# A change to a kernel

A Trainium2 kernel in Tile. Each change is traced through the code before it is run; then its result is given, and at the end why.

## The inputs

From the reference program:

~~~python
D_MODEL = 2048
BATCH = 1
SEQ = 256
DEPTH = 1
GLA_HEADS = 4
GLA_DK = D_MODEL // 16
GLA_DV = D_MODEL // 8
GLA_GATE_RANK = 16
GLA_GATE_TAU = 16.0
GLA_CHUNK = 64
CONV_WIDTH = 4
NSA_HEADS = 8
NSA_KV_HEADS = 2
NSA_GROUP = NSA_HEADS // NSA_KV_HEADS
NSA_HEAD_DIM = 128
CMP_BLOCK = 32
CMP_STRIDE = 16
CMP_HIDDEN = 128
SEL_BLOCK = 64
SEL_TOPK = 16
WINDOW = 512
Q_BLOCK = 128
D_FF = -(-8 * D_MODEL // (3 * 256)) * 256
EPS = 1e-6
NEG = -1e30
GLA_QK = GLA_HEADS * GLA_DK
GLA_VW = GLA_HEADS * GLA_DV
GLA_QKV = 2 * GLA_QK + GLA_VW
NSA_QW = NSA_HEADS * NSA_HEAD_DIM
NSA_KVW = NSA_KV_HEADS * NSA_HEAD_DIM
MIX_WIDTH = GLA_VW + NSA_QW
PROJ_SIZES = (GLA_QKV, GLA_GATE_RANK, GLA_VW, NSA_QW, NSA_KVW, NSA_KVW, NSA_KVW, NSA_KVW, NSA_KVW, NSA_KVW, 3 * NSA_HEADS)
PROJ_WIDTH = sum(PROJ_SIZES)
kernel_name = 'hybrid_gla_nsa_block'
_drawn_inputs = setup_inputs
def setup_inputs(seed: int = 0) -> dict:
    key = jax.random.key(seed)
    ks = jax.random.split(key, 22)
    def dense(k, shape, fan_in):
        return jax.random.normal(k, shape, jnp.float32) * fan_in ** -0.5
    def gain(k, d):
        return 1.0 + 0.02 * jax.random.normal(k, (DEPTH, d), jnp.float32)
    dh = NSA_HEAD_DIM
    return {
        'x': jax.random.normal(ks[0], (BATCH, SEQ, D_MODEL), jnp.float32),
        'attn_norm_g': gain(ks[1], D_MODEL),
        'w_in': dense(ks[2], (DEPTH, D_MODEL, PROJ_WIDTH), D_MODEL),
        'gla_conv_w': dense(ks[3], (DEPTH, CONV_WIDTH, GLA_QKV), CONV_WIDTH),
        'gla_gate_w2': dense(ks[4], (DEPTH, GLA_GATE_RANK, GLA_QK), GLA_GATE_RANK),
        'gla_gate_b': 0.02 * jax.random.normal(ks[5], (DEPTH, GLA_QK), jnp.float32),
        'gla_norm_g': gain(ks[6], GLA_DV),
        'nsa_q_norm_g': gain(ks[7], dh),
        'nsa_kc_norm_g': gain(ks[8], dh),
        'nsa_ks_norm_g': gain(ks[9], dh),
        'nsa_kw_norm_g': gain(ks[10], dh),
        'cmp_k_pos': 0.1 * jax.random.normal(ks[11], (DEPTH, CMP_BLOCK, dh), jnp.float32),
        'cmp_k_w1': dense(ks[12], (DEPTH, CMP_BLOCK * dh, CMP_HIDDEN), CMP_BLOCK * dh),
        'cmp_k_w2': dense(ks[13], (DEPTH, CMP_HIDDEN, dh), CMP_HIDDEN),
        'cmp_v_pos': 0.1 * jax.random.normal(ks[14], (DEPTH, CMP_BLOCK, dh), jnp.float32),
        'cmp_v_w1': dense(ks[15], (DEPTH, CMP_BLOCK * dh, CMP_HIDDEN), CMP_BLOCK * dh),
        'cmp_v_w2': dense(ks[16], (DEPTH, CMP_HIDDEN, dh), CMP_HIDDEN),
        'w_out': dense(ks[17], (DEPTH, MIX_WIDTH, D_MODEL), MIX_WIDTH),
        'ffn_norm_g': gain(ks[18], D_MODEL),
        'w_gate': dense(ks[19], (DEPTH, D_MODEL, D_FF), D_MODEL),
        'w_up': dense(ks[20], (DEPTH, D_MODEL, D_FF), D_MODEL),
        'w_down': dense(ks[21], (DEPTH, D_FF, D_MODEL), D_FF),
    }
def setup_inputs(seed=0):
    import zlib
    import numpy as np
    out = dict(_drawn_inputs(seed))
    spreads = {}
    factors = {'attn_norm_g': 4.508,
     'gla_gate_w2': 4.034,
     'gla_gate_b': 187.674,
     'gla_norm_g': 6.426,
     'nsa_q_norm_g': 8.0,
     'nsa_kc_norm_g': 200.0,
     'nsa_ks_norm_g': 8.0,
     'nsa_kw_norm_g': 8.0,
     'cmp_k_pos': 8.0,
     'ffn_norm_g': 13.061,
     'cmp_v_pos': 8.0}
    for name, (base, spread) in spreads.items():
        noise = np.random.default_rng([zlib.crc32(name.encode()), seed]).standard_normal(out[name].shape)
        drawn = base * np.exp(spread * noise) if base else spread * noise
        out[name] = __import__('jax').numpy.asarray(drawn.astype(out[name].dtype))
    for name, factor in factors.items():
        out[name] = (out[name] * factor).astype(out[name].dtype)
    return out
~~~

## The kernel

This version passes the check below. Parts that the changes do not touch are left out, as marked.

~~~python
from contextlib import ExitStack, nullcontext
import concourse.bass as bass
import concourse.tile as tile
from concourse import mybir
from concourse._compat import with_exitstack
from concourse.masks import make_identity
F32 = mybir.dt.float32
F32R = mybir.dt.float32r
BF16 = mybir.dt.bfloat16
AF = mybir.ActivationFunctionType
ALU = mybir.AluOpType
AX = mybir.AxisListType
P = 128
S = 256
NT = S // P
D = 2048
KT = D // P
DFF = 5632
FB = 512
NFB = DFF // FB
EPS = 1e-6
NEG = -1e30
ISQ = 128.0 ** -0.5
NCMP = 15
TAU = 16.0
WARM = (3, 2, 1)
LINE = 256
LEVELS = (0, 1, 2, 4, 8, 16, 32, 64)
NLEV = len(LEVELS)
C_LR, C_GO, C_NQ, C_KC, C_KS, C_KW, C_NG = 2048, 2064, 3088, 4112, 4624, 5136, 5648
@with_exitstack
def kernel_body(
    ctx: ExitStack, tc: tile.TileContext, x, attn_norm_g, w_in, conv_w, gate_w2, gate_b, gla_norm_g,
    q_g, kc_g, ks_g, kw_g, k_pos, k_w1, k_w2, v_pos, v_w1, v_w2, w_out, ffn_norm_g, w_gate, w_up, w_down,
    out,
):
    nc = tc.nc
    act, mm = nc.scalar.activation, nc.tensor.matmul
    TT, TS, STT = nc.vector.tensor_tensor, nc.vector.tensor_scalar, nc.vector.scalar_tensor_tensor
    kp = ctx.enter_context(tc.tile_pool(name="kp", bufs=1))
    gp = ctx.enter_context(tc.tile_pool(name="gp", bufs=1))
    pp = ctx.enter_context(tc.tile_pool(name="pp", bufs=8, space=bass.MemoryType.PSUM))
    wp = tc.alloc_tile_pool(name="wp", bufs=2)
    sp = tc.alloc_tile_pool(name="sp", bufs=1)
    cp = tc.alloc_tile_pool(name="cp", bufs=1)
    n_tiles = [0]
    def slot(pool, tag, bufs, align=None):
        def f(shape, dt=F32):
            n_tiles[0] += 1
            return pool.tile([P] + list(shape), dt, tag=tag, bufs=bufs, name=f"{tag}_{n_tiles[0]}", align_bytes=align)
        return f
    g4, g2, g1, small = slot(gp, "g4", 24, LINE), slot(sp, "g2", 13), slot(sp, "g1", 7), slot(sp, "sm", 12)
    def bank():
        n_tiles[0] += 1
        return pp.tile([P, 512], F32, tag="bank", name=f"bank_{n_tiles[0]}")
    def behind(op):
        return tc.issue_after(op.ins) if op is not None else nullcontext()
    def f32(t):
        return t.bitcast(F32)
    urgent, later = [], []
    def side():
        for queue in (urgent, later):
            while queue:
                try:
                    next(queue[0])
                    return
                except StopIteration:
                    queue.pop(0)
    def drain(queue):
        while queue:
            for _ in queue.pop(0):
                pass
    def drive(mains, pace):
        credit = 0.0
        for m in mains:
            for units in m:
                credit += units
                while credit >= pace:
                    side()
                    credit -= pace
    last = {}
    def weight(tag, nk, w, bufs, dt=F32R):
        n_tiles[0] += 1
        if tag == "raw":
            t = wp.tile([P, 4 * 536], dt, tag=tag, bufs=bufs, name=f"{tag}_{n_tiles[0]}")
            return t[:, :nk * w].rearrange("p (k w) -> p k w", w=w)
        line = LINE // 4
        t = wp.tile([P, 2, 9 * line], dt, tag=tag, bufs=bufs, name=f"{tag}_{n_tiles[0]}", align_bytes=LINE)
        return t[:, :nk, :w]
    def load(src, nk, w):
        r = weight("raw", nk, w, 3, F32)
        last["dma"] = nc.sync.dma_start(r, src)
        return r
    def split(r, nk, w, k0=0, fine=False):
        res = []
        for k in range(k0, nk, 2):
            h, o = weight("hi", 2, w, 4), weight("lo", 2, w, 4)
            for i, n in ((0, 1), (1, 1)) if fine else ((0, 2),):
                act(h[:, i:i + n], r[:, k + i:k + i + n], AF.Copy)
                TT(o[:, i:i + n], r[:, k + i:k + i + n], f32(h[:, i:i + n]), ALU.subtract)
            res += [(h[:, 0], o[:, 0]), (h[:, 1], o[:, 1])]
        return res
    def fetch(mat, k0, nk, c0, w):
        return load(mat[k0 * P:(k0 + nk) * P, c0:c0 + w].rearrange("(k p) w -> p k w", p=P), nk, w)
    xv = x.rearrange("(t p) d -> p t d", p=P)
    NQ = 4
    def load_x(q):
        xt = g4([NT, 512])
        nc.sync.dma_start(xt, xv[:, :, q * 512:(q + 1) * 512])
        return xt
    def small_loads():
        nc.sync.dma_start(rows[0:16, :], ffn_norm_g.rearrange("o (c p) -> (o c) p", p=P))
        for i, a in enumerate((q_g, kc_g, ks_g, kw_g)):
            nc.sync.dma_start(rows[16 + i:17 + i, :], a)
        nc.sync.dma_start(rows2[0:64, :], conv_w.rearrange("o i (c p) -> (o i c) p", p=P))
        nc.sync.dma_start(rows2[64:96, :], k_pos[0])
        nc.sync.dma_start(rows2[96:128, :], v_pos[0])
        nc.sync.dma_start(w2b[0:16, :], gate_w2[0])
        nc.sync.dma_start(w2b[16:17, :], gate_b)
        nc.sync.dma_start(gng, gla_norm_g.to_broadcast([P, 256]))
        nc.sync.dma_start(cw2[:, 0, :], k_w2[0])
        nc.sync.dma_start(cw2[:, 1, :], v_w2[0])
    wi = w_in[0]
    W0 = 528
    rows0, rows, rows2 = g1([P]), g1([P]), g1([P])
    w2b = cp.tile([17, 512], F32, name="w2b")
    gng = cp.tile([P, 256], F32, name="gng")
    cw2 = cp.tile([P, 2, P], F32, name="cw2")
    nc.sync.dma_start(rows0[0:16, :], attn_norm_g.rearrange("o (c p) -> (o c) p", p=P))
    x_sb, first = [g4([NT, 512])], [weight("raw", 4, W0, 3, F32)]
    for c in range(2):
        k = slice(2 * c, 2 * c + 2)
        nc.sync.dma_start(x_sb[0][:, :, c * 256:(c + 1) * 256], xv[:, :, c * 256:(c + 1) * 256])
        nc.sync.dma_start(first[0][:, k], wi[2 * c * P:(2 * c + 2) * P, C_LR:C_LR + W0].rearrange("(k p) w -> p k w", p=P))
    x_sb.append(load_x(1))
    first.append(fetch(wi, 4, 4, C_LR, W0))
    x_sb += [load_x(2), load_x(3)]
    warm = g1([2, P])
    nc.vector.memset(warm, 0.0)
    act(g1([P]), warm[:, 0, :], AF.Silu)
    wb = bank()
    def warm_up(n):
        for _ in range(n):
            mm(wb[:, :256], warm[:, 0, :], warm, start=True, stop=True)
    warm_up(WARM[0])
    ident = kp.tile([P, P], F32, name="ident")
    make_identity(nc, ident)
    mhalf = kp.tile([P, 16], F32, name="mhalf")
    nc.gpsimd.memset(mhalf, -0.5)
    def transpose(o, i, n=P):
        return nc.tensor.transpose(o, i, ident[:n, :n])
    def rsqrt_(o, i):
        nc.gpsimd.tensor_tensor(o, i, mhalf[:i.shape[0], :i.shape[1]], ALU.pow)
    cols = kp.tile([P, 164], F32, name="cols")
    pc = bank()
    have_rows = transpose(pc[:, 0:16], rows0[:16, :], 16)
    have_cols = nc.vector.tensor_copy(cols[:, 0:16], pc[:, 0:16])
# ... lines 158 to 160 left out
    kgain = cp.tile([P, 3], F32, name="kgain")
    def cols_rest():
        for _ in range(8):
            yield
        with behind(last["dma"]):
            small_loads()
        for _ in range(20):
            yield
        pc = bank()
        transpose(pc[:, 0:P], rows2)
        transpose(pc[:, P:P + 20], rows[:20, :], 20)
        nc.vector.tensor_copy(cols[:, 36:164], pc[:, 0:P])
        nc.vector.tensor_copy(cols[:, 16:36], pc[:, P:P + 20])
        TS(kgain, gains[:, 1:4], gains[:, 0:1], None, ALU.mult)
    def flip(src, q, gcol, hi, lo):
        for pair in range(2):
            p = bank()
            for j in range(2):
                k = 2 * pair + j
                for t in range(NT):
                    last["t"] = transpose(p[:, j * S + t * P:j * S + (t + 1) * P], src[:, t, k * P:(k + 1) * P])
                yield
            for part in range(2):
                for j in range(2):
                    k = 2 * pair + j
                    g, v = gcol[:, 4 * q + k:4 * q + k + 1], p[:, j * S:(j + 1) * S]
                    if part == 0:
                        last["a"] = act(hi[:, k, :], v, AF.Copy, scale=g)
                    else:
                        STT(lo[:, k, :], v, g, f32(hi[:, k, :]), ALU.mult, ALU.subtract)
    def squares(src, q, ss):
        for t in range(NT):
            junk = g2([512])
            act(junk, src[:, t, :], AF.Square, accum_out=ss[:, t, q:q + 1])
    def rms(out, ss):
        ms = small([NT])
        nc.vector.tensor_reduce(ms, ss, AX.X, ALU.add)
        TS(ms, ms, 1.0 / D, EPS, ALU.mult, ALU.add)
        rsqrt_(out, ms)
    def chunk(banks, xh, xl, ws, first_, end, parts=((0, 512),), t_first=False):
        order = [(k, t) for k in range(4) for t in range(NT)]
        if t_first:
            order.sort(key=lambda kt: kt[1])
        for k, t in order:
            wh, wl = ws[k]
            for i, (a, m) in enumerate(((xh, wh), (xh, wl), (xl, wh))):
                for (off, w), bk in zip(parts, banks):
                    last["mm"] = mm(
                        bk[t], a[:, k, t * P:(t + 1) * P], m[:, off:off + w],
                        start=(first_ and k == 0 and i == 0), stop=(end and k == 3 and i == 2))
                yield 2
    n_h, n_l = [], []
    def proj(c0, evac, parts=((0, 512),), start=None):
        w = parts[-1][0] + parts[-1][1]
        banks = [[bank()[:, :pw] for _ in range(NT)] for _, pw in parts]
        ws = start(0) if start else None
        for q in range(NQ):
            if not start:
                ws = split(fetch(wi, 4 * q, 4, c0, w), 4, w)
            for i, u in enumerate(chunk(banks, n_h[q], n_l[q], ws, q == 0, q == 3, parts)):
                yield u
                if start and i == 6 and q < 3:
                    with behind(last["mm"] if q == 0 else None):
                        nxt = start(q + 1)
            if start and q < 3:
                ws = nxt
        evac(banks)
    ssx = cp.tile([P, NT, NQ], F32, name="ssx")
    rx = cp.tile([P, NT], F32, name="rx")
    rx2 = cp.tile([P, NT], F32, name="rx2")
    def first_chunk(q):
        hi, lo = g4([4, S], F32R), g4([4, S], F32R)
# ... lines 233 to 244 left out
        for _ in turn:
# ... lines 246 to 257 left out
    lrT = cp.tile([17, S], F32, name="lrT")
    nc.gpsimd.memset(lrT, 1.0)
    gout = [g4([NT, 512]) for _ in range(2)]
    def ev_go(b):
        def f(banks):
            if b == 0:
                lr = small([NT, 16])
                for t in range(NT):
                    TS(lr[:, t, :], banks[0][t][:, 0:16], rx[:, t:t + 1], None, ALU.mult)
            for t in range(NT):
                at = 0
                for bk in banks:
                    src = bk[t][:, 16:] if b == 0 and at == 0 else bk[t]
                    n = src.shape[1]
                    act(gout[b][:, t, at:at + n], src, AF.Silu, scale=rx[:, t:t + 1])
                    at += n
            if b == 0:
                later.append(gla_gate(lr))
        return f
    lmask = cp.tile([P, NLEV, P], F32, name="lmask")
    cneg = cp.tile([P, 2, P], BF16, name="cneg")
    identb = cp.tile([P, P], BF16, name="identb")
    mneg = cp.tile([P, NT, NCMP], F32, name="mneg")
    mone = cp.tile([P, NT, NCMP], F32, name="mone")
    def affine(ap, pattern, base, cm, fill=0.0):
        nc.gpsimd.affine_select(
            out=ap, in_=ap, pattern=pattern, compare_op=ALU.is_ge, fill=fill, base=base, channel_multiplier=cm)
    def constants():
        nc.gpsimd.memset(lmask, ISQ)
        for li, l in enumerate(LEVELS):
            if l == 0:
                affine(lmask[:, li, :], [[-1, P]], 0, 1)
                affine(lmask[:, li, :], [[1, P]], 0, -1)
                continue
            nb = P // (2 * l)
            v = lmask[:, li, :].rearrange("p (b h i) -> p b h i", h=2, i=l)
            nc.gpsimd.memset(v[:, :, 0, :], 0.0)
            affine(v[:, :, 1, :], [[-2 * l, nb], [0, l]], 0, 1)
            affine(v[:, :, 1, :], [[2 * l, nb], [0, l]], l - 1, -1)
        cnegf = g1([2, P])
        nc.gpsimd.memset(cnegf, 0.0)
        affine(cnegf, [[0, 2], [-1, P]], 0, 1, NEG)
        nc.vector.tensor_copy(cneg, cnegf)
        nc.vector.tensor_copy(identb, ident)
        nc.gpsimd.memset(mneg, 0.0)
        affine(mneg, [[P, NT], [-16, NCMP]], -31, 1, NEG)
        nc.gpsimd.memset(mone, 1.0)
        affine(mone, [[P, NT], [-16, NCMP]], -31, 1, 0.0)
# ... lines 306 to 309 left out
        for _ in range(20):
# ... lines 311 to 315 left out
        for _ in range(24):
# ... lines 317 to 328 left out
        for _ in range(4):
# ... lines 330 to 336 left out
    v_sb = [g4([1024]) for _ in range(NT)]
    def turn_pair(src, pair):
        p = bank()
        for j in range(2):
            for t in range(NT):
                c = (2 * pair + j) * P
                transpose(p[:, j * S + t * P:j * S + (t + 1) * P], src[:, t, c:c + P])
            yield
        return p.rearrange("p (j s) -> p j s", j=2)
    def scaled(banks):
        u = g4([NT, 512])
        for t in range(NT):
            act(u[:, t, :], banks[0][t], AF.Copy, scale=rx[:, t:t + 1])
        return u
    def conv(u, ct, dst):
        for _ in range(8):
            yield
        for pair in range(2):
            ps = yield from turn_pair(u, pair)
            y = g2([2, S])
            for c in range(2):
                ch = ct + 2 * pair + c
                TS(y[:, c, :], ps[:, c, :], cw[:, 3, ch:ch + 1], None, ALU.mult)
                for i in range(1, 4):
                    STT(y[:, c, i:], ps[:, c, :S - i], cw[:, 3 - i, ch:ch + 1], y[:, c, i:], ALU.mult, ALU.add)
            yield from dst(pair, y)
    def ev_conv(ct, dst):
        def f(banks):
            urgent.append(conv(scaled(banks), ct, dst))
        return f
    def to_qk(dst):
        def f(pair, y):
            act(dst[:, 2 * pair:2 * pair + 2, :], y, AF.Silu)
            yield
        return f
    def to_v(b):
        def f(pair, y):
            act(y, y, AF.Silu)
            c0 = (4 * b + 2 * pair) * P
            for _ in range(10):
                yield
            p = bank()
            for t in range(NT):
                for c in range(2):
                    transpose(p[:, t * S + c * P:t * S + (c + 1) * P], y[:, c, t * P:(t + 1) * P])
                yield
            for t in range(NT):
                nc.scalar.copy(v_sb[t][:, c0:c0 + 2 * P], p[:, t * S:(t + 1) * S])
# ... lines 385 to 389 left out
        def cut(a, l):
            return a.rearrange("p h (n r i) -> p (h n) r i", r=2, i=l)
# ... lines 392 to 459 left out
    def gla_turn(h, y):
        for _ in range(20):
            yield
        if h % 2 == 0:
            m_h[h // 2], m_l[h // 2] = g4([4, S], F32R), g4([4, S], F32R)
        p = bank()
        for j in range(2):
            for t in range(NT):
                transpose(p[:, j * S + t * P:j * S + (t + 1) * P], y[:, t, j * P:(j + 1) * P])
            yield
        put_mix(h // 2, slice(2 * (h % 2), 2 * (h % 2) + 2), slice(0, S), p.rearrange("p (j s) -> p j s", j=2))
    def in_parts(hi, lo, ps):
        act(hi, ps, AF.Copy)
        TT(lo, ps, f32(hi), ALU.subtract)
    def put_mix(i, js, ts, ps):
        in_parts(m_h[i][:, js, ts], m_l[i][:, js, ts], ps)
    def gla_mix():
# ... lines 477 to 490 left out
        for _ in range(7):
# ... lines 492 to 494 left out
    def ev_kc(banks):
        urgent.append(turn_kc(scaled(banks)))
    def turn_kc(u):
        for _ in range(8):
            yield
        st["uT"] = g4([2, 2, S])
        for pair in range(2):
            ps = yield from turn_pair(u, pair)
            nc.scalar.copy(st["uT"][:, pair], ps)
        later.insert(1 if later else 0, compress())
    def ev_kv(br):
        def f(banks):
            if br == 0:
                for name, shape in (("kh", [2, 2, S]), ("kl", [2, 2, S]), ("vh", [2, NT, S]), ("vl", [2, NT, S])):
                    st[name] = g4(shape, F32R)
            if br == 1:
                gate = st["gate"] = cp.tile([P, NT, 24], F32, name="gate")
            for t in range(NT):
                pv = banks[1][t][:, :S]
                vh = st["vh"][:, br, t, :]
                act(vh, pv, AF.Copy, scale=rx[:, t:t + 1])
                STT(st["vl"][:, br, t, :], pv, rx[:, t:t + 1], f32(vh), ALU.mult, ALU.subtract)
                key_norm(br, t, banks[0][t])
                if br == 1:
                    gt = small([24])
                    TS(gt, banks[1][t][:, S:], rx[:, t:t + 1], -1.0, ALU.mult, ALU.mult)
                    TS(gt, gt, 80.0, None, ALU.min)
                    act(gt, gt, AF.Exp)
                    TS(gt, gt, 1.0, None, ALU.add)
                    nc.vector.reciprocal(gate[:, t, :], gt)
# ... lines 525 to 539 left out
    def key_turn(br, t, kk):
        for _ in range(12):
            yield
        p = bank()
        for h in range(2):
            transpose(p[:, h * P:(h + 1) * P], kk[:, h, :])
        yield
        g, pv = kgain[:, 1 + br:2 + br], p[:, :S].rearrange("p (h s) -> p h s", h=2)
        kh, kl = (st[name][:, br, :, t * P:(t + 1) * P] for name in ("kh", "kl"))
        act(kh, pv, AF.Copy, scale=g)
        STT(kl, pv, g, f32(kh), ALU.mult, ALU.subtract)
    kcm = cp.tile([P, 2 * NCMP], F32, name="kcm")
    vcm = [cp.tile([NCMP, 2, P], F32R, name=f"vcm{i}") for i in range(2)]
    N2 = 2 * NCMP
    def compress():
        uT = st["uT"]
        for w, w1 in enumerate((k_w1, v_w1)):
# ... lines 557 to 575 left out
            for _ in range(6):
                yield
            pt = bank()
            transpose(pt[:, :P], hs)
            hid = g1([32])
            nc.vector.tensor_reduce(hid, pt[:, :P].rearrange("p (g m) -> p m g", g=4), AX.X, ALU.add)
            act(hid, hid, AF.Silu)
            for _ in range(5):
                yield
            pk = bank()
            if w == 0:
                mm(pk[:N2, :P], hid[:, :N2], cw2[:, 0, :], start=True, stop=True)
                ss = small([1])
                junk = g1([P])
                act(junk[:N2], pk[:N2, :P], AF.Square, accum_out=ss[:N2])
                TS(ss[:N2], ss[:N2], 1.0 / 128, EPS, ALU.mult, ALU.add)
                rk = small([1])
                rsqrt_(rk[:N2], ss[:N2])
                kk = g1([P])
                TS(kk[:N2], pk[:N2, :P], rk[:N2], None, ALU.mult)
                for _ in range(25):
                    yield
                pt = bank()
                transpose(pt[:, :N2], kk[:N2, :], N2)
                TS(kcm, pt[:, :N2], kgain[:, 0:1], None, ALU.mult)
            else:
                for h in range(2):
                    mm(pk[:NCMP, h * P:(h + 1) * P], hid[:, h * NCMP:(h + 1) * NCMP], cw2[:, 1, :], start=True, stop=True)
                in_parts(vcm[0], vcm[1], pk[:NCMP, :S].rearrange("p (h d) -> p h d", h=2))
            yield
    nq, sc = {}, {}
    def ev_nq(kv):
        def f(banks):
            ss = small([NT, 4])
            q = g4([NT, 512])
            for t in range(NT):
                for j in range(4):
                    junk = g1([P])
                    act(junk, banks[0][t][:, j * P:(j + 1) * P], AF.Square, accum_out=ss[:, t, j:j + 1])
                nc.vector.tensor_copy(q[:, t, :], banks[0][t])
            s_ = sc[kv] = cp.tile([P, NT, 4], F32, name=f"sc{kv}")
            for t in range(NT):
                TS(s_[:, t, :], ss[:, t, :], rx2[:, t:t + 1], 1.0 / 128, ALU.mult, ALU.mult)
            TS(s_, s_, EPS, None, ALU.add)
            rsqrt_(s_.rearrange("p t h -> p (t h)"), s_.rearrange("p t h -> p (t h)"))
            for t in range(NT):
                TS(s_[:, t, :], s_[:, t, :], rx[:, t:t + 1], ISQ, ALU.mult, ALU.mult)
            urgent.append(turn_q(kv, q))
        return f
    def turn_q(kv, q):
        for _ in range(11):
            yield
        qf, qh, ql = g4([4, S]), g4([4, S], F32R), g4([4, S], F32R)
        for pair in range(2):
            js = slice(2 * pair, 2 * pair + 2)
            ps = yield from turn_pair(q, pair)
            in_parts(qh[:, js], ql[:, js], ps)
            nc.scalar.copy(qf[:, js], ps)
        nq[kv] = qf, qh, ql
    def nsa_scores(kv, t, res):
        ns, tb = (t + 1) * P, slice(t * P, (t + 1) * P)
        scv = sc[kv][:, t, :]
        qf, qh, ql = (a[:, :, tb] for a in nq[kv])
        kh, kl = (st[name][:, :, kv, :ns] for name in ("kh", "kl"))
        gv = st["gate"][:, t, 12 * kv:12 * kv + 12].rearrange("p (h b) -> p b h", b=3)
        pr = [g4([2, 2, ns]) for _ in range(2)] if t else [g4([4, 2, ns])]
        pr = [pr[j // 2][:, j % 2] if t else pr[0][:, j] for j in range(4)]
        mxs, nb, sums = small([4, 2]), small([4, 2]), small([4, 2])
        pc_ = bank()
        for j in range(4):
            p = bank()
            sv = p[:, :2 * ns].rearrange("p (b s) -> p b s", b=2)
            for i, (a, b) in enumerate(((qh, kh), (qh, kl), (ql, kh))):
                mm(sv, a[:, j], b, start=(i == 0), stop=False, skip_group_check=True)
                yield
            mm(sv[:, :, t * P:], identb, cneg, start=False, stop=True, skip_group_check=True)
            mm(pc_[:, j * NCMP:(j + 1) * NCMP], qf[:, j], kcm[:, kv * NCMP:(kv + 1) * NCMP],
               start=True, stop=True)
            yield
            nc.vector.tensor_reduce(mxs[:, j, :], sv, AX.X, ALU.max)
            TS(nb[:, j, :], mxs[:, j, :], scv[:, j:j + 1], -1.0, ALU.mult, ALU.mult)
            for b in range(2):
                act(pr[j][:, b, :], sv[:, b, :], AF.Exp, bias=nb[:, j, b:b + 1], scale=scv[:, j:j + 1],
                    accum_out=sums[:, j, b:b + 1])
        c = small([4, NCMP])
        TT(c, pc_[:, :4 * NCMP].rearrange("p (h n) -> p h n", h=4), scv.unsqueeze(2).to_broadcast([P, 4, NCMP]), ALU.mult)
        TT(c, c, mneg[:, t, :].unsqueeze(1).to_broadcast([P, 4, NCMP]), ALU.add)
        mx = small([4])
        nc.vector.tensor_reduce(mx, c, AX.X, ALU.max)
        TT(c, c, mx.unsqueeze(2).to_broadcast([P, 4, NCMP]), ALU.subtract)
        act(c, c, AF.Exp)
        sm = small([4])
        nc.vector.tensor_reduce(sm, c, AX.X, ALU.add)
        nc.vector.reciprocal(sm, sm)
        TT(sm, sm, gv[:, 0, :], ALU.mult)
        TT(c, c, mone[:, t, :].unsqueeze(1).to_broadcast([P, 4, NCMP]), ALU.mult)
        TT(c, c, sm.unsqueeze(2).to_broadcast([P, 4, NCMP]), ALU.mult)
        rs = small([4, 2])
        nc.vector.reciprocal(rs, sums)
        TT(rs, rs, gv[:, 1:3, :].rearrange("p b h -> p h b"), ALU.mult)
        for j in range(4):
            for b in range(2):
                TS(pr[j][:, b, :], pr[j][:, b, :], rs[:, j, b:b + 1], None, ALU.mult)
        res.update(pr=pr, c=c)
    def nsa_out(kv, t, res):
        pr, c, tb = res["pr"], res["c"], slice(t * P, (t + 1) * P)
        if t == 0:
            m_h[2 + kv], m_l[2 + kv] = g4([4, S], F32R), g4([4, S], F32R)
        todo = [None] + [(b, s_) for b in range(2) for s_ in range(t + 1)]
        pts = []
        def turn(i):
            pt = bank()
            n = P if i else NCMP
            for j in range(4):
                src = pr[j][:, todo[i][0], todo[i][1] * P:(todo[i][1] + 1) * P] if i else c[:, j, :]
                transpose(pt[:n, j * P:(j + 1) * P], src)
                if j % 2:
                    yield
            pts.append((g2([512], F32R)[:n], g2([512], F32R)[:n]))
            in_parts(*pts[i], pt[:n, :])
        po = bank()
        yield from turn(0)
        for i, at in enumerate(todo):
            if i + 1 < len(todo):
                yield from turn(i + 1)
            vh, vl = (st[v][:, at[0], at[1], kv * P:(kv + 1) * P] for v in ("vh", "vl")) if i else (v[:, kv, :] for v in vcm)
            for j, (v, p) in enumerate(((vh, pts[i][0]), (vh, pts[i][1]), (vl, pts[i][0]))):
                mm(po, v, p, start=(i == 0 and j == 0), stop=(i == len(todo) - 1 and j == 2))
                yield
        put_mix(2 + kv, slice(0, 4), tb, po.rearrange("p (j s) -> p j s", j=4))
    def nsa_mix():
        tiles = [(kv, t) for kv in range(2) for t in range(NT)]
        res = {u: {} for u in tiles}
        def ready(u):
            while u[0] not in nq:
                yield
        for i, u in enumerate(tiles):
            yield from ready(u)
            yield from nsa_scores(*u, res[u])
            if i:
                yield from nsa_out(*tiles[i - 1], res[tiles[i - 1]])
        for _ in range(2):
            yield
        yield from nsa_out(*tiles[-1], res[tiles[-1]])
    h_sb = []
    hT_h, hT_l = [], []
    ssh = kp.tile([P, NT, NQ], F32, name="ssh")
    hscale, hback = kp.tile([P, NT], F32, name="hscale"), kp.tile([P, NT], F32, name="hback")
    def w_out_half(half):
        for n in range(4):
            banks = [bank() for _ in range(NT)]
            for c in range(2):
                i = 2 * half + c
                ws = split(fetch(w_out[0], 4 * i, 4, n * 512, 512), 4, 512)
                yield from chunk([banks], m_h[i], m_l[i], ws, c == 0, c == 1)
            for t in range(NT):
                TT(h_sb[n][:, t, :], banks[t], h_sb[n][:, t, :], ALU.add)
            if half:
                hi, lo = g4([4, S], F32R), g4([4, S], F32R)
                hT_h.append(hi)
                hT_l.append(lo)
                urgent.append(turn_h(n, hi, lo))
    PAIRS7 = (0, 2, 4)
    OLD = (1, 3)
    ORDER0 = OLD + (0, 2, 5, 4, 6, 7)
    forms = {}
    turned = set()
    def pair_forms(pair, v):
        f = g2([4, P])
        a0, a1, b0, b1 = v[:, 0, :P], v[:, 0, P:], v[:, 1, :P], v[:, 1, P:]
        TT(f[:, 0], b1, a1, ALU.subtract)
        TT(f[:, 1], f[:, 0], b0, ALU.subtract)
        TT(f[:, 2], b0, b1, ALU.subtract)
        TT(f[:, 3], a0, f[:, 1], ALU.add)
        r = forms[pair] = g4([2, 4, P], F32R)
        in_parts(r[:, 0], r[:, 1], f)
    def turn_h(n, hi, lo):
        for _ in range(4 if n < 3 else 0):
            yield
        squares(h_sb[n], n, ssh)
        if n == 0:
            TS(hback, ssh[:, :, 0], 1.0 / 512, EPS, ALU.mult, ALU.add)
            rsqrt_(hscale, hback)
            TT(hback, hback, hscale, ALU.mult)
        hs = g4([NT, 512])
        for t in range(NT):
            act(hs[:, t, :], h_sb[n][:, t, :], AF.Copy, scale=hscale[:, t:t + 1])
        for pair in range(2):
            p = bank()
            for j in range(2):
                k = 2 * pair + j
                for t in range(NT):
                    transpose(p[:, j * S + t * P:j * S + (t + 1) * P], hs[:, t, k * P:(k + 1) * P])
                yield
            v = g2([2, S])
            for j in range(2):
                k = 2 * pair + j
                g = fg[:, 4 * n + k:4 * n + k + 1]
                act(v[:, j, :], p[:, j * S:(j + 1) * S], AF.Copy, scale=g)
            ks = slice(2 * pair, 2 * pair + 2)
            in_parts(hi[:, ks, :], lo[:, ks, :], v)
            turned.update((4 * n + 2 * pair, 4 * n + 2 * pair + 1))
            if 2 * n + pair in PAIRS7:
                pair_forms(2 * n + pair, v)
    rf = kp.tile([P, NT], F32, name="rf")
    fw = {}
    def ffn_pools():
        nonlocal g2, small, wp
        for pool in (cp, sp, wp):
            pool.release()
        fs = ctx.enter_context(tc.tile_pool(name="fs", bufs=1, reuse_waits="tile"))
        wp = ctx.enter_context(tc.tile_pool(name="fw", bufs=1, reuse_waits="tile"))
        g2, small = slot(fs, "f2", 10), slot(fs, "fm", 4)
        for tag, bufs in (("fhi", 4), ("flo", 4), ("fraw", 3)):
            fw[tag] = slot(wp, tag, bufs, LINE)
    def load4(parts):
        r, at = fw["fraw"]([4, 512]) if fw else weight("raw", 4, 512, 3, F32), 0
        for mat, k0, nk, c0 in parts:
            nc.sync.dma_start(r[:, at:at + nk], mat[k0 * P:(k0 + nk) * P, c0:c0 + 512].rearrange("(k p) w -> p k w", p=P))
            at += nk
        return r
    def parts_of(src):
        n = src.shape[1]
        hi, lo = fw["fhi"]([4, 512], F32R), fw["flo"]([4, 512], F32R)
        in_parts(hi[:, :n], lo[:, :n], src)
        return hi, lo
    def gate_up(fb, aTs, before):
        hi, lo = g4([4, S], F32R), g4([4, S], F32R)
        aTs.append((hi, lo))
        banks = {}
        last7 = max(PAIRS7, key=(ORDER0 if fb == 0 else range(8)).index)
        todo = dict.fromkeys((1, 5, 6, 7), 3 * len(PAIRS7))
        todo.update(dict.fromkeys((2, 3, 4), 3 * len(PAIRS7) + 6 * (8 - len(PAIRS7))))
        todo[8] = 6 * (8 - len(PAIRS7))
        def product(q, a, w, k):
            if q not in banks:
                banks[q] = bank()
                new = True
            else:
                new = False
            for i, (x, m) in enumerate(((a[0], w[0]), (a[0], w[1]), (a[1], w[0]))):
                todo[q] -= 1
                mm(banks[q], x, m[k] if isinstance(m, tuple) else m[:, k], start=new and i == 0, stop=todo[q] == 0)
        def tokens(k, t):
            assert k in turned
            return tuple(x[k // 4][:, k % 4, t * P:(t + 1) * P] for x in (hT_h, hT_l))
        for at, pair in enumerate(ORDER0 if fb == 0 else range(8)):
            if fb == 0 and at == len(OLD):
                ffn_pools()
            a, b = 2 * pair, 2 * pair + 1
            r = load4([(m[0], a, 2, fb * FB) for m in (w_gate, w_up)])
            if pair in PAIRS7:
                w = parts_of(r[:, 0:3])
                s1, s2 = g4([2, 512]), g4([2, 512])
                TT(s1, r[:, 1:3], r[:, 3:4].to_broadcast([P, 2, 512]), ALU.add)
                TT(s2[:, 0], s1[:, 1], r[:, 1], ALU.add)
                TT(s2[:, 1], s2[:, 0], r[:, 0], ALU.add)
                f = [tuple(forms[pair][:, i, j] for i in range(2)) for j in range(4)]
                product(1, tokens(b, 0), w, 1)
                yield 2
                product(2, tokens(a, 0), w, 0)
                yield 2
                product(3, f[3], w, 2)
                yield 2
                w = fw["fhi"]([4, 512], F32R), fw["flo"]([4, 512], F32R)
                in_parts(w[0][:, 0:2], w[1][:, 0:2], s1)
                in_parts(w[0][:, 2:4], w[1][:, 2:4], s2)
                for q, x, k in ((5, f[0], 0), (7, f[2], 1), (6, f[1], 2), (4, tokens(a, 1), 3)):
                    product(q, x, w, k)
                    yield 2
            else:
                w = parts_of(r) if fw else tuple(zip(*split(r, 4, 512)))
                for q, t, m in ((2, 0, 0), (3, 0, 1), (4, 1, 0), (8, 1, 1)):
                    for j in range(2):
                        product(q, tokens(a + j, t), w, 2 * m + j)
                        yield 2
            if pair == last7:
                q1, u, q5u, q7u, q57u = (g2([512]) for _ in range(5))
                act(q1, banks[1], AF.Copy)
                TT(u, banks[6], q1, ALU.add)
                TT(q5u, banks[5], u, ALU.subtract)
                TT(q7u, banks[7], u, ALU.add)
                TT(q57u, banks[5], q7u, ALU.subtract)
                if before is not None:
                    urgent.append(before)
        if fb == 0:
            drain(urgent)
            rms(rf, ssh)
            TT(rf, rf, hback, ALU.mult)
        gs = []
        for t, (g, gq, u_, uq) in enumerate(((q1, 2, q5u, 3), (q7u, 4, q57u, 8))):
            TT(g, banks[gq], g, ALU.add)
            act(g, g, AF.Silu, scale=rf[:, t:t + 1])
            TT(u_, banks[uq], u_, ALU.add)
            STT(g, u_, rf[:, t:t + 1], g, ALU.mult, ALU.mult)
            gs.append(g)
        turns[fb] = turn_act(gs, hi, lo)
    turns = {}
    def turn_act(gs, hi, lo):
        for t in range(NT):
            ts = slice(t * P, (t + 1) * P)
            p = bank()
            for j in range(4):
                transpose(p[:, j * P:(j + 1) * P], gs[t][:, j * P:(j + 1) * P])
                if j % 2:
                    yield
            pv = p.rearrange("p (j s) -> p j s", j=4)
            in_parts(hi[:, :, ts], lo[:, :, ts], pv)
    def down(f0, aTs, last):
        for n in range(4):
            banks = [bank() for _ in range(NT)]
            for f, (ah, al) in enumerate(aTs):
                wh, wl = parts_of(load4([(w_down[0], 4 * (f0 + f), 4, n * 512)]))
                ws = [(wh[:, k], wl[:, k]) for k in range(4)]
                end = f == len(aTs) - 1
                yield from chunk([banks], ah, al, ws, f == 0, end, t_first=last and end)
            for t in range(NT):
                for c in range(0, 512, 256 if last else 512):
                    cs = slice(c, c + (256 if last else 512))
                    TT(h_sb[n][:, t, cs], banks[t][:, cs], h_sb[n][:, t, cs], ALU.add)
                    if last:
                        nc.sync.dma_start(out[t * P:(t + 1) * P, n * 512 + c:n * 512 + c + 256], h_sb[n][:, t, cs])
    drive([proj(C_LR, ev_go(0), ((0, 256), (256, 272)), first_chunk)], 2)
    constants()
    drive([proj(C_GO + 512, ev_go(1)), proj(0, ev_conv(0, to_qk(qT))), proj(512, ev_conv(4, to_qk(kT))),
           proj(1024, ev_conv(8, to_v(0))), proj(1536, ev_conv(12, to_v(1)))], 1.5)
    later.append(gla_mix())
    drive([proj(C_KC, ev_kc), proj(C_KS, ev_kv(0), ((0, 256), (256, 256))),
           proj(C_KW, ev_kv(1), ((0, 256), (256, 280))), proj(C_NQ, ev_nq(0))], 2.5)
    later.append(nsa_mix())
    drive([proj(C_NQ + 512, ev_nq(1))], 2.5)
    h_sb += [load_x(q) for q in range(NQ)]
    drive([w_out_half(0)], 2)
    drain(urgent)
    drain(later)
    drive([w_out_half(1)], 6)
    groups = [range(0, 3), range(3, 6), range(6, 9), range(9, 11)]
    for i, fbs in enumerate(groups):
        aTs = []
        for f in fbs:
            drive([gate_up(f, aTs, turns.get(f - 1) if f > fbs[0] else None)], 2 if f == 0 else 3)
        urgent.append(turns[fbs[-1]])
        drive([down(fbs[0], aTs, i == len(groups) - 1)], 3)
_INS = ['x', 'attn_norm_g', 'w_in', 'gla_conv_w', 'gla_gate_w2', 'gla_gate_b', 'gla_norm_g', 'nsa_q_norm_g',
        'nsa_kc_norm_g', 'nsa_ks_norm_g', 'nsa_kw_norm_g', 'cmp_k_pos', 'cmp_k_w1', 'cmp_k_w2', 'cmp_v_pos',
        'cmp_v_w1', 'cmp_v_w2', 'w_out', 'ffn_norm_g', 'w_gate', 'w_up', 'w_down']
def kernel(**inputs):
    import numpy as _np
    import concourse.bacc as _bacc
    import concourse.tile as _tile
    from concourse import mybir as _mybir
    from concourse.bass_utils import run_bass_kernel_spmd as _run
    nc = _bacc.Bacc("TRN2", target_bir_lowering=False, num_devices=1)
    arrays, args = {}, []
    for name in _INS:
        a = _np.ascontiguousarray(inputs[name])
        if name == 'x':
            a = a.reshape(S, D)
        arrays[f"in_{name}_dram"] = a
        args.append(nc.dram_tensor(f"in_{name}_dram", a.shape, _mybir.dt.from_np(a.dtype), kind="ExternalInput").ap())
    args.append(nc.dram_tensor("out_0_dram", (S, D), _mybir.dt.float32, kind="ExternalOutput").ap())
    with _tile.TileContext(nc) as tc:
        kernel_body(tc, *args)
    r = _run(nc, [arrays], core_ids=[0])
    return r.results[0]["out_0_dram"].reshape(1, S, D)
~~~

## The check

Each version is built for the chip and then run in the instruction-level simulator with its race detector on. The run must end, and the outputs must be finite and agree with the reference within bounds. A version can fail by a data race, a semaphore race, a deadlock, NaN or inf, wrong values, a read of memory that it has not written, or a refusal by the build. The simulator fills memory that was never written with NaN and refuses most reads of bytes that still belong to an earlier tile. Tile gives a tile its slot at its first write; tiles of one tag take their slots in the order in which the code first writes them, while other ready work may be reordered; a deadlock over slots is found when the kernel is built. The race detector takes semaphore waits and drains, with what follows from them, as order. Queue order serves between TensorE's matmuls and transposes, except in the row-tile case below; on another engine it does not order a compute instruction's write after an earlier compute instruction's read, whatever the distance. It also counts as data races, when nothing orders them, two engines on one PSUM bank and 32-partition quadrant, reads included; two matmuls from different row tiles of one tiling mode into one bank and quadrant; and two Pool instructions in which different Q7 cores both read or both write the same 16 partitions, the cores being counted from each operand's start partition. A wait on an engine's compute instruction covers its earlier compute instructions. Most reads of SBUF or PSUM bytes last written under another tensor's name are refused, padding included.

## Change 1, to the kernel above

~~~diff
--- before.py
+++ after.py
@@ -39,10 +39,10 @@
     TT, TS, STT = nc.vector.tensor_tensor, nc.vector.tensor_scalar, nc.vector.scalar_tensor_tensor
     kp = ctx.enter_context(tc.tile_pool(name="kp", bufs=1))
     gp = ctx.enter_context(tc.tile_pool(name="gp", bufs=1))
-    pp = ctx.enter_context(tc.tile_pool(name="pp", bufs=8, space=bass.MemoryType.PSUM))
+    pp = tc.alloc_tile_pool(name="pp", bufs=8, space=bass.MemoryType.PSUM)
+    cp = tc.alloc_tile_pool(name="cp", bufs=1)
+    sp = tc.alloc_tile_pool(name="sp", bufs=1)
     wp = tc.alloc_tile_pool(name="wp", bufs=2)
-    sp = tc.alloc_tile_pool(name="sp", bufs=1)
-    cp = tc.alloc_tile_pool(name="cp", bufs=1)
     n_tiles = [0]
     def slot(pool, tag, bufs, align=None):
         def f(shape, dt=F32):
@@ -735,9 +735,9 @@
                 hT_h.append(hi)
                 hT_l.append(lo)
                 urgent.append(turn_h(n, hi, lo))
-    PAIRS7 = (0, 2, 4)
+    PAIRS7, PAIRS7_0 = (0, 2, 4, 6), (0, 2, 4)
     OLD = (1, 3)
-    ORDER0 = OLD + (0, 2, 5, 4, 6, 7)
+    ORDER0 = OLD + (0, 5, 2, 6, 4, 7)
     forms = {}
     turned = set()
     def pair_forms(pair, v):
@@ -779,122 +779,125 @@
                 pair_forms(2 * n + pair, v)
     rf = kp.tile([P, NT], F32, name="rf")
     fw = {}
-    def ffn_pools():
-        nonlocal g2, small, wp
-        for pool in (cp, sp, wp):
+    def ffn_psum():
+        nonlocal pq
+        pp.release()
+        pq = ctx.enter_context(tc.tile_pool(name="pq", bufs=4, space=bass.MemoryType.PSUM, reuse_waits="tile"))
+    pq = None
+    def two_banks():
+        n_tiles[0] += 1
+        return pq.tile([P, 2, 512], F32, tag="two", name=f"two_{n_tiles[0]}")
+    def ffn_sbuf():
+        nonlocal small
+        for pool in (wp, sp, cp):
             pool.release()
-        fs = ctx.enter_context(tc.tile_pool(name="fs", bufs=1, reuse_waits="tile"))
-        wp = ctx.enter_context(tc.tile_pool(name="fw", bufs=1, reuse_waits="tile"))
-        g2, small = slot(fs, "f2", 10), slot(fs, "fm", 4)
-        for tag, bufs in (("fhi", 4), ("flo", 4), ("fraw", 3)):
-            fw[tag] = slot(wp, tag, bufs, LINE)
+        fp = ctx.enter_context(tc.tile_pool(name="fp", bufs=1, reuse_waits="tile"))
+        for tag, bufs in (("fraw", 3), ("fw", 4), ("fe", 2)):
+            fw[tag] = slot(fp, tag, bufs, LINE)
+        small = slot(fp, "fm", 4)
     def load4(parts):
         r, at = fw["fraw"]([4, 512]) if fw else weight("raw", 4, 512, 3, F32), 0
         for mat, k0, nk, c0 in parts:
             nc.sync.dma_start(r[:, at:at + nk], mat[k0 * P:(k0 + nk) * P, c0:c0 + 512].rearrange("(k p) w -> p k w", p=P))
             at += nk
         return r
-    def parts_of(src):
-        n = src.shape[1]
-        hi, lo = fw["fhi"]([4, 512], F32R), fw["flo"]([4, 512], F32R)
-        in_parts(hi[:, :n], lo[:, :n], src)
-        return hi, lo
+    def parts_of(r, n=4):
+        if not fw:
+            return split(r, n, 512)
+        w = fw["fw"]([2, 4, 512], F32R)
+        in_parts(w[:, 0, :n], w[:, 1, :n], r[:, :n])
+        return [(w[:, 0, k], w[:, 1, k]) for k in range(n)]
+    BANKS = {1: ("a", 0), 6: ("a", 1), 7: ("b", 0), 5: ("b", 1), 2: ("c", 0), 3: ("c", 1), 4: ("d", 0), 8: ("d", 1)}
     def gate_up(fb, aTs, before):
         hi, lo = g4([4, S], F32R), g4([4, S], F32R)
         aTs.append((hi, lo))
+        order, sevens = (ORDER0, PAIRS7_0) if fb == 0 else (range(8), PAIRS7)
+        last7 = max(sevens, key=order.index)
+        n7, n8 = 3 * len(sevens), 6 * (8 - len(sevens))
+        total = {q: (0 if q == 8 else n7) + (n8 if q in (2, 3, 4, 8) else 0) for q in BANKS}
+        done = dict.fromkeys(BANKS, 0)
         banks = {}
-        last7 = max(PAIRS7, key=(ORDER0 if fb == 0 else range(8)).index)
-        todo = dict.fromkeys((1, 5, 6, 7), 3 * len(PAIRS7))
-        todo.update(dict.fromkeys((2, 3, 4), 3 * len(PAIRS7) + 6 * (8 - len(PAIRS7))))
-        todo[8] = 6 * (8 - len(PAIRS7))
-        def product(q, a, w, k):
-            if q not in banks:
-                banks[q] = bank()
-                new = True
-            else:
-                new = False
-            for i, (x, m) in enumerate(((a[0], w[0]), (a[0], w[1]), (a[1], w[0]))):
-                todo[q] -= 1
-                mm(banks[q], x, m[k] if isinstance(m, tuple) else m[:, k], start=new and i == 0, stop=todo[q] == 0)
+        def bank_of(q):
+            name, i = BANKS[q]
+            if name not in banks:
+                banks[name] = two_banks()
+            return banks[name][:, i]
+        def product(q, a, w):
+            for x, m in ((a[0], w[0]), (a[0], w[1]), (a[1], w[0])):
+                done[q] += 1
+                mm(bank_of(q), x, m, start=done[q] == 1, stop=done[q] == total[q])
         def tokens(k, t):
             assert k in turned
             return tuple(x[k // 4][:, k % 4, t * P:(t + 1) * P] for x in (hT_h, hT_l))
-        for at, pair in enumerate(ORDER0 if fb == 0 else range(8)):
+        for at, pair in enumerate(order):
             if fb == 0 and at == len(OLD):
-                ffn_pools()
+                ffn_sbuf()
             a, b = 2 * pair, 2 * pair + 1
             r = load4([(m[0], a, 2, fb * FB) for m in (w_gate, w_up)])
-            if pair in PAIRS7:
-                w = parts_of(r[:, 0:3])
-                s1, s2 = g4([2, 512]), g4([2, 512])
-                TT(s1, r[:, 1:3], r[:, 3:4].to_broadcast([P, 2, 512]), ALU.add)
-                TT(s2[:, 0], s1[:, 1], r[:, 1], ALU.add)
-                TT(s2[:, 1], s2[:, 0], r[:, 0], ALU.add)
+            if pair in sevens:
+                w = parts_of(r, 3)
                 f = [tuple(forms[pair][:, i, j] for i in range(2)) for j in range(4)]
-                product(1, tokens(b, 0), w, 1)
-                yield 2
-                product(2, tokens(a, 0), w, 0)
-                yield 2
-                product(3, f[3], w, 2)
-                yield 2
-                w = fw["fhi"]([4, 512], F32R), fw["flo"]([4, 512], F32R)
-                in_parts(w[0][:, 0:2], w[1][:, 0:2], s1)
-                in_parts(w[0][:, 2:4], w[1][:, 2:4], s2)
-                for q, x, k in ((5, f[0], 0), (7, f[2], 1), (6, f[1], 2), (4, tokens(a, 1), 3)):
-                    product(q, x, w, k)
+                for q, x, k in ((1, tokens(b, 0), 1), (2, tokens(a, 0), 0), (3, f[3], 2)):
+                    product(q, x, w[k])
+                    yield 2
+                TT(r[:, 2], r[:, 2], r[:, 3], ALU.add)
+                TT(r[:, 3], r[:, 3], r[:, 1], ALU.add)
+                TT(r[:, 1], r[:, 1], r[:, 2], ALU.add)
+                TT(r[:, 0], r[:, 0], r[:, 1], ALU.add)
+                w = parts_of(r)
+                for q, x, k in ((5, f[0], 3), (7, f[2], 2), (6, f[1], 1), (4, tokens(a, 1), 0)):
+                    product(q, x, w[k])
                     yield 2
             else:
-                w = parts_of(r) if fw else tuple(zip(*split(r, 4, 512)))
+                w = parts_of(r)
                 for q, t, m in ((2, 0, 0), (3, 0, 1), (4, 1, 0), (8, 1, 1)):
                     for j in range(2):
-                        product(q, tokens(a + j, t), w, 2 * m + j)
+                        product(q, tokens(a + j, t), w[2 * m + j])
                         yield 2
             if pair == last7:
-                q1, u, q5u, q7u, q57u = (g2([512]) for _ in range(5))
-                act(q1, banks[1], AF.Copy)
-                TT(u, banks[6], q1, ALU.add)
-                TT(q5u, banks[5], u, ALU.subtract)
-                TT(q7u, banks[7], u, ALU.add)
-                TT(q57u, banks[5], q7u, ALU.subtract)
+                e = fw["fe"]([5, 512])
+                act(e[:, 1], bank_of(1), AF.Copy)
+                TT(e[:, 0], bank_of(6), e[:, 1], ALU.add)
+                TT(e[:, 3], bank_of(7), e[:, 0], ALU.add)
+                TT(e[:, 2:5:2], bank_of(5).unsqueeze(1).to_broadcast([P, 2, 512]), e[:, 0:4:3], ALU.subtract)
                 if before is not None:
                     urgent.append(before)
         if fb == 0:
-            drain(urgent)
             rms(rf, ssh)
             TT(rf, rf, hback, ALU.mult)
-        gs = []
-        for t, (g, gq, u_, uq) in enumerate(((q1, 2, q5u, 3), (q7u, 4, q57u, 8))):
-            TT(g, banks[gq], g, ALU.add)
+        for t, name in enumerate("cd"):
+            g = e[:, 1 + 2 * t]
+            TT(e[:, 1 + 2 * t:3 + 2 * t], banks[name], e[:, 1 + 2 * t:3 + 2 * t], ALU.add)
             act(g, g, AF.Silu, scale=rf[:, t:t + 1])
-            TT(u_, banks[uq], u_, ALU.add)
-            STT(g, u_, rf[:, t:t + 1], g, ALU.mult, ALU.mult)
-            gs.append(g)
-        turns[fb] = turn_act(gs, hi, lo)
+            STT(g, e[:, 2 + 2 * t], rf[:, t:t + 1], g, ALU.mult, ALU.mult)
+        turns[fb] = turn_act(e, hi, lo)
     turns = {}
-    def turn_act(gs, hi, lo):
+    def turn_act(e, hi, lo):
+        p = two_banks()
         for t in range(NT):
-            ts = slice(t * P, (t + 1) * P)
-            p = bank()
             for j in range(4):
-                transpose(p[:, j * P:(j + 1) * P], gs[t][:, j * P:(j + 1) * P])
+                transpose(p[:, t, j * P:(j + 1) * P], e[:, 1 + 2 * t, j * P:(j + 1) * P])
                 if j % 2:
                     yield
-            pv = p.rearrange("p (j s) -> p j s", j=4)
-            in_parts(hi[:, :, ts], lo[:, :, ts], pv)
+        hi, lo = (x.rearrange("p j (t s) -> p t j s", t=NT) for x in (hi, lo))
+        pv = p.rearrange("p t (j s) -> p t j s", j=4)
+        act(hi, pv, AF.Copy)
+        TT(lo, pv, f32(hi), ALU.subtract)
     def down(f0, aTs, last):
         for n in range(4):
-            banks = [bank() for _ in range(NT)]
+            two = two_banks()
             for f, (ah, al) in enumerate(aTs):
-                wh, wl = parts_of(load4([(w_down[0], 4 * (f0 + f), 4, n * 512)]))
-                ws = [(wh[:, k], wl[:, k]) for k in range(4)]
+                ws = parts_of(load4([(w_down[0], 4 * (f0 + f), 4, n * 512)]))
                 end = f == len(aTs) - 1
-                yield from chunk([banks], ah, al, ws, f == 0, end, t_first=last and end)
-            for t in range(NT):
-                for c in range(0, 512, 256 if last else 512):
-                    cs = slice(c, c + (256 if last else 512))
-                    TT(h_sb[n][:, t, cs], banks[t][:, cs], h_sb[n][:, t, cs], ALU.add)
-                    if last:
-                        nc.sync.dma_start(out[t * P:(t + 1) * P, n * 512 + c:n * 512 + c + 256], h_sb[n][:, t, cs])
+                yield from chunk([[two[:, t] for t in range(NT)]], ah, al, ws, f == 0, end, t_first=last and end)
+            if not last:
+                TT(h_sb[n], two, h_sb[n], ALU.add)
+                continue
+            for t in range(NT):
+                for c in range(0, 512, 256):
+                    cs = slice(c, c + 256)
+                    TT(h_sb[n][:, t, cs], two[:, t, cs], h_sb[n][:, t, cs], ALU.add)
+                    nc.sync.dma_start(out[t * P:(t + 1) * P, n * 512 + c:n * 512 + c + 256], h_sb[n][:, t, cs])
     drive([proj(C_LR, ev_go(0), ((0, 256), (256, 272)), first_chunk)], 2)
     constants()
     drive([proj(C_GO + 512, ev_go(1)), proj(0, ev_conv(0, to_qk(qT))), proj(512, ev_conv(4, to_qk(kT))),
@@ -909,7 +912,9 @@
     drain(urgent)
     drain(later)
     drive([w_out_half(1)], 6)
-    groups = [range(0, 3), range(3, 6), range(6, 9), range(9, 11)]
+    drain(urgent)
+    ffn_psum()
+    groups = [range(f, min(f + 2, NFB)) for f in range(0, NFB, 2)]
     for i, fbs in enumerate(groups):
         aTs = []
         for f in fbs:
~~~

### Trace

1. The hunks in order.
- Pools: `pp` becomes `alloc_tile_pool`; SBUF order becomes cp, sp, wp.
- `PAIRS7` gains 6, fb 0 keeps (0, 2, 4) and `ORDER0` is permuted. `forms[6]` is a new g4 tile.
- `ffn_psum` releases `pp` and opens `pq` with 4 slots of `[P, 2, 512]`. `ffn_sbuf` releases wp, sp, cp and opens `fp` with tags fraw, fw, fe, fm.
- `parts_of` returns (hi, lo) pairs. `gate_up` uses two-bank tiles a to d, sums weights in place in `r`, and collects results in `e`.
- `turn_act` takes one two-bank tile and writes `hi`, `lo` once at its end. `down` uses one two-bank tile.
- Tail: `drain(urgent)`, `ffn_psum()`, and `groups` of two blocks.

2. FFN SBUF space. New: fraw 3 x 8192 = 24576, fw 4 x 16384 = 65536, fe 2 x 10240 = 20480, sum 110592. Old: fhi 32768 + flo 32768 + fraw 24576 + f2 20480 = 110592. These are equal, and every LINE-aligned size is a multiple of 256. With gp at 24 x 4096 = 98304 the sum is 208896, leaving about 3,900 bytes of about 212,800 for kp and fm. The printed kp tiles are 512 + 64 + 656 + 32 + 8 + 8 + 8 = 1288 bytes before padding. The FFN phase fits as before. In the earlier phase the only growth is alignment of wp's hi and lo tags after cp and sp; that total is not formed here.

3. Does releasing `pp` while cp, sp and wp are open break pool nesting? `pp` is PSUM and the others are SBUF. Whether nesting is checked across spaces is not shown, so no fault is drawn from it. After `ffn_psum()`, does anything call `bank()`? `gate_up`, `turn_act` and `down` all call `two_banks()`. The preceding `drain(urgent)` finishes every `turn_h`, and `drain(later)` came before it. None of the remaining FFN code uses the old bank or g2 factories.

4. Weight sums in place. Initially r = (r0, r1, r2, r3). `parts_of(r, 3)` reads slices 0..2 first. Then r2' = r2+r3, r3' = r3+r1, r1' = r1+r2+r3, r0' = r0+r1+r2+r3. Old product 5 used r1+r3 (now index 3), 7 used r2+r3 (index 2), 6 used r1+r2+r3 (index 1), 4 used the full sum (index 0). The tuple `((5, f[0], 3), (7, f[2], 2), (6, f[1], 1), (4, tokens(a, 1), 0))` agrees. Write-after-read on `r` is a tracked dependency of one tile.

5. Flags. fb 0: n7 = 9, n8 = 30; q2, q3, q4 total 39, q8 30, the others 9. Later: n7 = 12, n8 = 24. Each seven-pair gives a q three matmuls and each eight-pair gives six, so the stops land on the last one. Each q has its own bank inside its pair, so a start clears no partner's bits.

6. Evacuation. e1 = b1, e0 = b6+e1 = u, e3 = b7+u, then e[2:5:2] = b5 - e[0:4:3], giving e2 = b5-u and e4 = b5-e3. These are the old q5u and q57u. Tile c holds (2, 3) and adds to e[1:3]; d holds (4, 8) and adds to e[3:5]. Both sums are right. Each VectorE op has one PSUM tensor and fp32 output. `e` is fully written before these reads.

7. Forms and g4 slots. `forms[6]` comes from n = 3, pair 0, finished by `drain(urgent)`. Live g4 in FFN: h_sb 4, hT 8, forms 4, two blocks' hi/lo 4, sum 20 of 24, with two more for the next block. That holds.

8. PSUM slots. a, b, c, d fill four slots. `before` is appended only after a and b are evacuated, so its `two_banks()` can take a freed slot. In `down` the c and d evacuations precede the new tiles in code order. No slot cycle appears.

9. Is `turn_act` complete before its `hi`, `lo` are read? It needs five `next` calls: four yields, then `act(hi, pv, AF.Copy)` and the subtract on the fifth. In `gate_up` of a group's second block, units before pair 7 total 4 x 14 + 3 x 16 = 104, and after it 120. Side calls in pair 7 are 40 - 34 = 6, enough to finish `before`. For fb 1 the order is `range(8)`, so the same count holds.

10. Now `down` of a two-block group, such as (0, 1). `urgent.append(turns[1])` comes just before it. The f = 0 chunk yields 2 twenty-four times; credit first reaches 3 after yields 2, 3, 5, 6 and 8. That makes the first five calls, and the fifth writes block 1's `hi` and `lo` before the generator resumes into f = 1. Block 0's tiles were finished in step 9. The order is sufficient. The middle group (4, 5) is the same.

11. The last group. `range(0, NFB, 2)` with NFB = 11 gives 0, 2, 4, 6, 8, 10, and `min(f + 2, NFB)` makes the last `range(10, 11)`: one block. Old groups had at least two, since the last was `range(9, 11)`. Is there any time for block 10's turn? `gate_up(10, aTs, None)` only stores `turns[10] = turn_act(e, hi, lo)`, a generator whose body has not started. `urgent.append(turns[10])` queues it, with no drain. `drive([down(10, aTs, True)], 3)` then starts `down`: n = 0, `two_banks()`, f = 0, `load4`, `parts_of`, and `chunk` with `ah, al` = block 10's hi, lo.

12. In that chunk, `t_first` is true, so (k, t) = (0, 0) is first. `mm(bk[t], a[:, k, t * P:(t + 1) * P], ...)` with `a = xh` is issued before the first `yield 2`. No side call has occurred. The fifth call comes only after the eighth yield, by which point eight of the 24 matmuls of n = 0 have been issued. Thus the first reads of block 10's hi and lo for output columns 0..511 precede, in program order, the only writes of those tiles. Tile cannot treat a later write as the producer of an earlier read. The g4 tiles are fresh, made at the top of `gate_up(10, ...)`, and have no writer before this read.

13. Do n = 1..3 matter? They come after the write, so they would be right; only the first reads of n = 0 have lost their producer. No line between `gate_up` and `down` repairs this: `if fb == 0` no longer drains, and even before it did so only for block 0.

14. Weighing. The read in step 12 is certain on every schedule. It touches tiles that have no slot or hold unwritten or earlier-tile bytes, so a refused read of unwritten memory is expected before any numeric comparison. Pool nesting (step 3) and alignment (step 2) are lesser possibilities. The builder could also express the missing slot as a deadlock. The forecast is a failure by a read of memory that was never written.

Verdict before the run: it reads memory that it has not written, or goes out of bounds (chance of passing: 3 in 100).

### Result

The version read memory that it had not written, or went out of bounds.

~~~text
RuntimeError: Attempt to read data for sbuf tensor g4_1138_8244 (id: 936) accessed memory that's potentially conflicting with
  - g4_986_6628 (line 50, id: 812)
~~~

## Trying a fix

Steps 11 and 12 found it. From `n_tiles`, `g4_1138` and `g4_986` lie 152 names apart: two groups of 76, matching `hi` of blocks 10 and 6. Line 50 belongs to the older tile. A one-block group needs its turn drained before `down`; larger groups keep their overlap.

~~~diff
--- before.py
+++ after.py
@@ -921,4 +921,6 @@
             drive([gate_up(f, aTs, turns.get(f - 1) if f > fbs[0] else None)], 2 if f == 0 else 3)
         urgent.append(turns[fbs[-1]])
+        if len(fbs) == 1:
+            drain(urgent)
         drive([down(fbs[0], aTs, i == len(groups) - 1)], 3)
 _INS = ['x', 'attn_norm_g', 'w_in', 'gla_conv_w', 'gla_gate_w2', 'gla_gate_b', 'gla_norm_g', 'nsa_q_norm_g',
~~~

The drain runs all of `turns[10]`, so `hi` and `lo` are written before `down` issues its first matmul. Its two-bank tile can take the slot of `a` or `b`, already evacuated, and blocks 8 and 9 have finished with their g4 tiles, so no slot cycle is expected. Two-block groups already write in time by step 10. The remaining risk is a numeric or race fault that the refused read hid. Chance of passing: 90 in 100.

The patched version passed the check.

The run confirms that the drain cures the fault: block 10's `hi` and `lo` now have their writes before the first read, and the run showed no second fault. The patched version was not run on a chip. The only pending turn is block 10's, so only its overlap with `down`'s first chunk is given up. Two-block groups keep theirs, and the remainder of `groups` is the only one-block group, so no other place needs mending.

## Why change 1 failed

Program order decides the case: Tile can only make a read wait for a write that the code has already traced, and queueing a generator on `urgent` traces nothing. Before the change the last group was `range(9, 11)`, where block 9's chunk gave the five side calls that block 10's turn needed. A chip (not run) would feed old bytes into output columns 0 to 511, because nothing writes the operands first.

The trace in hindsight. The forecast was right, and by the true cause. Steps 11 and 12 decided it. Recounted: 104 and 120 units give 34 and 40 calls, so six remain in pair 7; eight yields of 2 at pace 3 give five calls; the FFN pools, without the tag `fm`, sum to 110592 bytes on both sides. Step 3 left pool nesting across spaces open and step 2 left the early-phase total open; since the simulator ran, the build accepted both. It also settles that step 14's possible deadlock did not arise. The patched version passed with the pools and the two-block groups unchanged, which agrees with steps 9 and 10.

To carry over. When a change regroups loop trips and the operands are written by a generator advanced by side calls, take the smallest group, including the remainder, and count the calls needed for the write against those made before the first read.
